# A change to a kernel

A Trainium2 kernel in raw Bass. Each change is traced through the code before it is run; then its result is given, and at the end why.

## The inputs

From the reference program:

~~~python
D_MODEL = 1024
BATCH = 1
SEQ = 2048
DEPTH = 1
DEC_BATCH = 8
DEC_SEQ = 8
PAST_LEN = 4096
PAGE_SIZE = 128
RET_HEADS = 4
RET_DK = 128
RET_DV = 128
RET_WIDTH = RET_HEADS * RET_DV
RET_CHUNK = 128
MLA_HEADS = 8
MLA_NOPE = 64
MLA_ROPE = 32
MLA_V = 64
MLA_WIDTH = MLA_HEADS * MLA_V
Q_LORA = 384
KV_LORA = 256
Q_BLOCK = 128
ROPE_BASE = 10000.0
EPS = 1e-6
N_IN = 2 * RET_HEADS * RET_DK + 2 * RET_WIDTH + Q_LORA + KV_LORA + MLA_ROPE + MLA_WIDTH + 2 * D_MODEL
kernel_name = 'retention_mla_gated_hybrid_step'
_drawn_inputs = setup_inputs
def setup_inputs(seed: int = 0) -> dict:
    key = jax.random.key(seed)
    ks = jax.random.split(key, 20)
    f32 = jnp.float32
    n_pages = PAST_LEN // PAGE_SIZE
    n_pool = (5 * DEC_BATCH * n_pages) // 4
    def nrm(k, shape, scale):
        return jax.random.normal(k, shape, f32) * scale
    x_prompt = nrm(ks[0], (BATCH, SEQ, D_MODEL), 1.0)
    x_sample = nrm(ks[1], (DEC_BATCH, DEC_SEQ, D_MODEL), 1.0)
    cache_kv_latent = nrm(ks[2], (DEPTH, n_pool, PAGE_SIZE, KV_LORA), 1.0)
    cache_k_rope = nrm(ks[3], (DEPTH, n_pool, PAGE_SIZE, MLA_ROPE), 1.0)
    state_retention = nrm(ks[4], (DEPTH, DEC_BATCH, RET_HEADS, RET_DK, RET_DV), 0.5)
    page_table = jax.random.permutation(ks[5], n_pool)[:DEC_BATCH * n_pages].reshape(DEC_BATCH, n_pages).astype(jnp.int32)
    norm_gain = 1.0 + nrm(ks[6], (DEPTH, D_MODEL), 0.02)
    w_in = nrm(ks[7], (DEPTH, D_MODEL, N_IN), D_MODEL ** -0.5)
    q_norm_gain = 1.0 + nrm(ks[8], (DEPTH, Q_LORA), 0.02)
    kv_norm_gain = 1.0 + nrm(ks[9], (DEPTH, KV_LORA), 0.02)
    w_uq = nrm(ks[10], (DEPTH, Q_LORA, MLA_HEADS * (MLA_NOPE + MLA_ROPE)), Q_LORA ** -0.5)
    w_uk = nrm(ks[11], (DEPTH, KV_LORA, MLA_HEADS, MLA_NOPE), KV_LORA ** -0.5)
    w_uv = nrm(ks[12], (DEPTH, KV_LORA, MLA_HEADS, MLA_V), KV_LORA ** -0.5)
    w_branch_ret = nrm(ks[13], (DEPTH, RET_WIDTH, D_MODEL), RET_WIDTH ** -0.5)
    w_branch_mla = nrm(ks[14], (DEPTH, MLA_WIDTH, D_MODEL), MLA_WIDTH ** -0.5)
    w_out = nrm(ks[15], (DEPTH, D_MODEL, D_MODEL), D_MODEL ** -0.5)
    final_norm_gain = 1.0 + nrm(ks[16], (D_MODEL,), 0.02)
    return {'x_prompt': x_prompt, 'x_sample': x_sample,
            'cache_kv_latent': cache_kv_latent, 'cache_k_rope': cache_k_rope,
            'state_retention': state_retention, 'page_table': page_table,
            'norm_gain': norm_gain, 'w_in': w_in, 'q_norm_gain': q_norm_gain,
            'kv_norm_gain': kv_norm_gain, 'w_uq': w_uq, 'w_uk': w_uk, 'w_uv': w_uv,
            'w_branch_ret': w_branch_ret, 'w_branch_mla': w_branch_mla, 'w_out': w_out,
            'final_norm_gain': final_norm_gain}
def setup_inputs(seed=0):
    import zlib
    import numpy as np
    out = dict(_drawn_inputs(seed))
    spreads = {}
    factors = {'cache_kv_latent': 7.208,
     'cache_k_rope': 8.0,
     'q_norm_gain': 8.0,
     'kv_norm_gain': 2.719,
     'final_norm_gain': 2.86}
    for name, (base, spread) in spreads.items():
        noise = np.random.default_rng([zlib.crc32(name.encode()), seed]).standard_normal(out[name].shape)
        drawn = base * np.exp(spread * noise) if base else spread * noise
        out[name] = __import__('jax').numpy.asarray(drawn.astype(out[name].dtype))
    for name, factor in factors.items():
        out[name] = (out[name] * factor).astype(out[name].dtype)
    return out
~~~

## The kernel

This version passes the check below. Parts that the changes do not touch are left out, as marked.

~~~python
import math
from contextlib import ExitStack
import numpy as np
import concourse.bass as bass
from concourse import mybir
F32 = mybir.dt.float32
F32R = mybir.dt.float32r
I32 = mybir.dt.int32
ALU = mybir.AluOpType
ACT = mybir.ActivationFunctionType
AX = mybir.AxisListType
ds = bass.ds
P = 128
D_MODEL, SEQ, DEC_B, DEC_T, PAST = 1024, 2048, 8, 8, 4096
# ... lines 15 to 84 left out
def front(nc, T):
# ... lines 86 to 119 left out
    with ExitStack() as ctx:
# ... lines 121 to 183 left out
        (first, consts, memset, halves, squared, squared_v, mean, rs, scaled, turned, h_his, h_los, w_his, w_los, z_mm, sig, z_v, z_a,
         p_in, p_hi, p_lo, pe_up) = (sem("a_" + x) for x in (
# ... lines 186 to 192 left out
        S = {x: sem("m_" + x) for x in names}
# ... lines 194 to 431 left out
        def _(g_):
# ... lines 433 to 446 left out
            def tile(e, k):
# ... lines 448 to 457 left out
                elif k == -2:
# ... lines 459 to 462 left out
                    g_.tensor_tensor(qk_lo[:, :, 0:w], zqk, qk_hi[:, :, 0:w].bitcast(F32), ALU.subtract).then_inc(S["qkl"], 1)
                elif k == -1:
                    done(g_, "cgh", e)
                    g_.tensor_tensor(cg_lo[:, :, 0:w], zcq, cg_hi[:, :, 0:w].bitcast(F32), ALU.subtract).then_inc(S["cgl"], 1)
# ... lines 467 to 474 left out
                elif k == (2 if sample else 3):
                    done(g_, "ah", e)
                    g_.tensor_tensor(a_lo[0:w, :, 0:w], am[0:w, :, 0:w], a_hi[0:w, :, 0:w].bitcast(F32), ALU.subtract).then_inc(S["al"], 1)
# ... lines 478 to 481 left out
                elif k == 7 and not sample:
                    done(g_, "sh", e)
                    g_.tensor_tensor(st_lo[:], st[:], st_hi[:].bitcast(F32), ALU.subtract).then_inc(S["sl"], 1)
                elif k == (29 if sample else 8):
                    done(g_, "roh", e)
                    g_.tensor_tensor(ro_lo[:, :, 0:w], zg[:, :, 0:w], ro_hi[:, :, 0:w].bitcast(F32), ALU.subtract).then_inc(S["rol"], 1)
# ... lines 488 to 510 left out
        def _(a):
# ... lines 512 to 521 left out
            def high_h(s, k):
                a.wait_ge(turned, NKT * s + min(s, 1) + k + 1)
                a.activation(h_hi[:, k, 0:ST], bk[:, turn_bank(s, k), :], ACT.Copy, scale=gain[:, k:k + 1]).then_inc(h_his, 1)
            def high_w(i):
# ... lines 526 to 530 left out
                a.activation(w_hi[:, i % 2, :, 0:m], w_raw[:, i % 2, :, 0:m], ACT.Copy).then_inc(w_his, 1)
# ... lines 532 to 536 left out
            def evict(s, c, b):
# ... lines 538 to 540 left out
                if c == PE_TILE:
                    a.wait_ge(z_mm, q + 1)
                    a.wait_ge(squared, 4 * s + 3)
                    a.activation(sg[0:m, b, 0:n], bk[m:2 * m, q % 3, 0:n], ACT.Copy).then_inc(pe_up, 1)
# ... lines 545 to 558 left out
            def copy(out, src, name):
                a.activation(out, src, ACT.Copy).then_inc(S[name], 1)
# ... lines 561 to 564 left out
            def tile(e, k):
# ... lines 566 to 589 left out
                elif k == 1:
# ... lines 591 to 595 left out
                    if sample:
                        for h in range(RH):
                            i = a.activation(kt_hi[0:w, h], grid(B4)[0:w, h], ACT.Copy, scale=GAMMA[h] ** DEC_T)
# ... lines 599 to 604 left out
                    for x in range(2):
                        i = a.activation(qs[0:w, 4 * x:4 * x + 4], bk[0:w, B2 + x, 0:4 * QD].rearrange("p (h d) -> p h d", d=QD),
                                         ACT.Copy, scale=rstd[0:w, 1:2])
# ... lines 608 to 622 left out
                if k == 3 and not sample:
# ... lines 624 to 628 left out
                    a.activation(pe_hi[:], bk[0:ROPE, B1, KL:KL + P], ACT.Copy)
                    copy(ct_hi[:, :, n % 2], bk[:, B1, 0:KL].rearrange("p (c t) -> p c t", c=KC), "cth")
                elif k == 5:
# ... lines 632 to 639 left out
                    for x in range(2):
                        out = qd_hi[0:NOPE] if sample else qt_hi[0:QD]
                        rows = slice(0, NOPE if sample else QD)
                        i = a.activation(out[:, 4 * x:4 * x + 4], bk[rows, B2 + x, 0:4 * w].rearrange("p (h t) -> p h t", t=w), ACT.Copy)
                        if sample:
                            i = a.activation(by_seq(qd_hi)[:, 4 * x:4 * x + 4], turned_rows(x), ACT.Copy)
# ... lines 646 to 656 left out
                elif k == 7 and not sample:
                    done(a, "hr", e)
                    for h in range(RH):
                        i = a.activation(os[:, h], os[:, h], ACT.Copy, scale=hr[:, h:h + 1])
                    i.then_inc(S["on"], 1)
                    if n % 2:
                        done(a, "kn", e)
                        a.activation(kn_hi[0], pairs(B2), ACT.Copy)
# ... lines 665 to 674 left out
                if sample:
                    if k >= 6 and k % 2 == 0 and (k - 6) // 2 < UNITS:
# ... lines 677 to 681 left out
                        a.activation(ss_hi, state[j % 2], ACT.Copy).then_inc(s_high, 1)
# ... lines 683 to 696 left out
            for k in range(NKT):
                a.wait_ge(turned, NKT + 1)
                a.activation(h_hi[:, k, ST:ST + NS], bk[:, 3, k * NS:(k + 1) * NS], ACT.Copy, scale=gain[:, k:k + 1]).then_inc(h_his, 1)
            load_w(2)
            for g in range(LAST):
# ... lines 702 to 709 left out
                if k is not None:
# ... lines 711 to 713 left out
                    a.activation(PIECES[k][0], piece_raw(k), ACT.Copy, scale=q_gain[:, k:k + 1] if k < QC else 1.0).then_inc(p_hi, 1)
# ... lines 715 to 718 left out
                if g == LQ + 14:
                    a.wait_ge(lq_in, 16)
                    done(a, "o", LQ_TILE - 1)
                    a.activation(ukt_hi, ukt_raw, ACT.Copy).then_inc(lq_hi, 1)
                for c in range(KC):
                    if g == LQ + 22 + 2 * c:
                        a.wait_ge(lq_made, KC)
                        a.wait_ge(st_q, 32 * LQ_TILE)
                        a.activation(ql[c][:, :, 0:NS].rearrange("p b (h t) -> p h b t", h=NH),
                                     bk[:, B0 + c].rearrange("p (h b t) -> p h b t", h=NH, b=DEC_B), ACT.Copy).then_inc(lq_oh, 1)
# ... lines 729 to 732 left out
        def _(v):
# ... lines 734 to 752 left out
            def low_h(s, k):
                v.wait_ge(h_his, NKT * s + NKT * min(s, 1) + k + 1)
                v.scalar_tensor_tensor(h_lo[:, k, 0:ST], bk[:, turn_bank(s, k), :], gain[:, k:k + 1], h_hi[:, k, 0:ST].bitcast(F32),
                                       ALU.mult, ALU.subtract).then_inc(h_los, 1)
            def low_w(i):
# ... lines 758 to 760 left out
                v.tensor_tensor(low, w_raw[:, i % 2, :, 0:m], w_hi[:, i % 2, :, 0:m].bitcast(F32),
                                ALU.subtract).then_inc(w_los, 1)
# ... lines 763 to 780 left out
            def low(out, src, hi, name):
                v.tensor_tensor(out, src, hi.bitcast(F32), ALU.subtract).then_inc(S[name], 1)
# ... lines 783 to 786 left out
            def tile(e, k):
# ... lines 788 to 801 left out
                elif k == 0:
# ... lines 803 to 817 left out
                    v.tensor_tensor(ke[0:w, 0:16], ka[0:w, 0:16], kb[0:w, 16:32], ALU.subtract)
# ... lines 819 to 821 left out
                elif k == 1:
                    done(v, "kth", e)
                    if sample:
                        for h in range(RH):
                            i = v.scalar_tensor_tensor(kt_lo[0:w, h], grid(B4)[0:w, h], GAMMA[h] ** DEC_T, kt_hi[0:w, h].bitcast(F32),
                                                       ALU.mult, ALU.subtract)
# ... lines 828 to 838 left out
                    v.tensor_tensor(x[:, :, 0, :], ra[0:w, :, 0, :], rb[0:w, :, 1, :], ALU.subtract)
# ... lines 840 to 849 left out
                elif k == 3 and not sample:
                    done(v, "cth", e)
                    v.tensor_tensor(pe_lo[:], bk[0:ROPE, B1, KL:KL + P], pe_hi[:].bitcast(F32), ALU.subtract)
# ... lines 853 to 863 left out
                elif k == 5:
# ... lines 865 to 867 left out
                    for x in range(2):
                        i = v.tensor_tensor(out[:, 4 * x:4 * x + 4], bk[rows, B2 + x, 0:4 * w].rearrange("p (h t) -> p h t", t=w),
                                            hi[:, 4 * x:4 * x + 4].bitcast(F32), ALU.subtract)
                        if sample:
                            i = v.tensor_tensor(by_seq(qd_lo)[:, 4 * x:4 * x + 4], turned_rows(x),
                                                by_seq(qd_hi)[:, 4 * x:4 * x + 4].bitcast(F32), ALU.subtract)
# ... lines 874 to 883 left out
                elif k == 7 and not sample:
                    if n % 2:
                        done(v, "knh", e)
                        done(v, "red", e)
                        v.tensor_tensor(kn_lo[0], pairs(B2), kn_hi[0].bitcast(F32), ALU.subtract)
# ... lines 889 to 895 left out
                if sample:
                    if k >= 6 and k % 2 == 0 and (k - 6) // 2 < UNITS:
                        j = (k - 6) // 2
                        v.wait_ge(s_high, j + 1)
                        v.tensor_tensor(ss_lo, state[j % 2], ss_hi.bitcast(F32), ALU.subtract).then_inc(s_low, 1)
# ... lines 901 to 936 left out
            for k in range(NKT):
                v.wait_ge(h_his, 2 * NKT)
                v.scalar_tensor_tensor(h_lo[:, k, ST:ST + NS], bk[:, 3, k * NS:(k + 1) * NS], gain[:, k:k + 1],
                                       h_hi[:, k, ST:ST + NS].bitcast(F32), ALU.mult, ALU.subtract).then_inc(h_los, 1)
            for g in range(LAST):
# ... lines 942 to 949 left out
                if k is not None:
# ... lines 951 to 953 left out
                    v.scalar_tensor_tensor(PIECES[k][1], piece_raw(k), q_gain[:, k:k + 1] if k < QC else 1.0, PIECES[k][0].bitcast(F32),
                                           ALU.mult, ALU.subtract).then_inc(p_lo, 1)
# ... lines 956 to 962 left out
                if g == LQ + 15:
                    v.wait_ge(lq_hi, 1)
                    v.tensor_tensor(ukt_lo, ukt_raw, ukt_hi.bitcast(F32), ALU.subtract).then_inc(lq_lo, 1)
                for c in range(KC):
                    if g == LQ + 23 + 2 * c:
                        v.wait_ge(lq_oh, c + 1)
                        v.tensor_tensor(ql[c][:, :, NS:2 * NS].rearrange("p b (h t) -> p h b t", h=NH),
                                        bk[:, B0 + c].rearrange("p (h b t) -> p h b t", h=NH, b=DEC_B),
                                        ql[c][:, :, 0:NS].rearrange("p b (h t) -> p h b t", h=NH).bitcast(F32),
                                        ALU.subtract).then_inc(lq_ol, 1)
# ... lines 973 to 1188 left out
def attend_paged(nc, T, ident, head, uv, ol):
# ... lines 1190 to 1192 left out
    with ExitStack() as ctx:
# ... lines 1194 to 1217 left out
        S = {x: sem("p_" + x) for x in groups + units + seqs + thirds}
# ... lines 1219 to 1295 left out
        def _(g):
# ... lines 1297 to 1309 left out
            def values_low(b, u, j):
# ... lines 1311 to 1317 left out
                g.tensor_tensor(nat[t % 3][1][0:rows, 0:n], src, nat[t % 3][0][0:rows, 0:n].bitcast(F32), ALU.subtract).then_inc(S["nl"], 1)
# ... lines 1319 to 1330 left out
        def _(a):
            a.wait_ge(consts, 48)
            def keys_high(b, u, j):
# ... lines 1334 to 1338 left out
                a.activation(rt[s][:, 0:rw], bk[:, 2, 0:rw], ACT.Copy, scale=flip[:, 0:1]).then_inc(S["lth"], 1)
                for c in range(2):
                    third(a, "tq", b, j, 1 + c)
                    a.activation(lt[s][0][:, c, 0:w], bk[:, c, 0:w], ACT.Copy).then_inc(S["lth"], 1)
# ... lines 1343 to 1353 left out
            def probs_high(b, u, m):
# ... lines 1355 to 1358 left out
                if m + 1 < NU:
                    a.activation(pt[s][:, :, :, 0:NS].rearrange("p g k q -> p k g q"),
                                 bk[:, 5].rearrange("p (k g q) -> p k g q", k=G, g=2), ACT.Copy).then_inc(S["pth"], 1)
                else:
                    a.activation(pt[s][0:DEC_T, 0, 0, 0:NS], bk[0:DEC_T, 5, 0:NS], ACT.Copy).then_inc(S["pth"], 1)
            def values_high(b, u, j):
                third(a, "tq", b, j, 2)
                grp(a, "pv", b, j - 3)
                a.activation(nat[j % 3][0][:], lat[:, u, j * G:(j + 1) * G], ACT.Copy).then_inc(S["nha"], 1)
            def low_rows(b, u, j):
# ... lines 1369 to 1372 left out
                a.activation(low_q[:, s, 0:w], bk[64:128, 3 + s, 0:w], ACT.Copy).then_inc(S["low"], 1)
            keys_high(0, 0, 0)
            for t in range(N + LAG + 2):
# ... lines 1376 to 1378 left out
                if b == DEC_B - 2:
                    a.wait_ge(uv_in, 16)
                    a.activation(uv[:, 0], uv_raw, ACT.Copy).then_inc(uv_high, 1)
                if b is not None:
                    grp(a, "pv", b, NG)
                    seq(a, "of", b - 1)
                    a.activation(oc[:], bk[:, 6, 0:KL], ACT.Copy).then_inc(S["oc"], 1)
# ... lines 1386 to 1395 left out
        def _(v):
# ... lines 1397 to 1399 left out
            def keys_low(b, u, j):
# ... lines 1401 to 1406 left out
                for c in range(2):
                    third(v, "lth", b, j, 1 + c)
                    v.tensor_tensor(lt[s][1][:, c, 0:w], bk[:, c, 0:w], lt[s][0][:, c, 0:w].bitcast(F32), ALU.subtract).then_inc(S["ltl"], 1)
# ... lines 1410 to 1416 left out
            def probs_low(b, u, m):
                s = side(u, m)
                unit(v, "pth", b, m)
                if m + 1 < NU:
                    low, high = (pt[s][:, :, :, e * NS:e * NS + NS].rearrange("p g k q -> p k g q") for e in (1, 0))
                    v.tensor_tensor(low, bk[:, 5].rearrange("p (k g q) -> p k g q", k=G, g=2), high.bitcast(F32),
                                    ALU.subtract).then_inc(S["ptl"], 1)
                else:
                    v.tensor_tensor(pt[s][0:DEC_T, 0, 0, NS:2 * NS], bk[0:DEC_T, 5, 0:NS], pt[s][0:DEC_T, 0, 0, 0:NS].bitcast(F32),
                                    ALU.subtract).then_inc(S["ptl"], 1)
# ... lines 1427 to 1464 left out
            def result(b):
                seq(v, "of", b)
                seq(v, "fin", b - 1)
                if b == DEC_B - 1:
                    v.wait_ge(uv_high, 1)
                    v.tensor_tensor(uv[:, 1], uv_raw, uv[:, 0].bitcast(F32), ALU.subtract).then_inc(uv_low, 1)
# ... lines 1471 to 1479 left out
                v.tensor_tensor(low, own[:], high.bitcast(F32), ALU.subtract).then_inc(S["fin"], 1)
# ... lines 1481 to 1581 left out
def attend(nc, T, early, ident, head, vt0, w_raw, uv, ol):
# ... lines 1583 to 1587 left out
    with ExitStack() as ctx:
# ... lines 1589 to 1606 left out
        S = {x: sem("t_" + x) for x in CR}
        zin = [sem(f"t_zin{u}") for u in range(2)]
        vin, ready = [sem(f"t_vin{u}") for u in range(2)], sem("t_ready")
        gate_in, made, gated, ao_h, ao_l, ao_st, ro_in, first_in, joined, opened = (sem("t_" + x) for x in "gate_in made gated ao_h ao_l ao_st ro_in first_in joined opened".split())
# ... lines 1611 to 1682 left out
        def _(g):
# ... lines 1684 to 1691 left out
            def split(i):
# ... lines 1693 to 1696 left out
                g.tensor_tensor(w[1], w_raw[:], w[0].bitcast(F32), ALU.subtract).then_inc(w_low, 1)
# ... lines 1698 to 1714 left out
        def _(a):
            def step(r, g, first, mid, last):
                def high(j):
# ... lines 1718 to 1721 left out
                    a.activation(pt[:, c % 4, 0:n, 0], bk[:, 5 + c % 2, 0:n * P].rearrange("p (m q) -> p m q", q=P),
                                 ACT.Copy).then_inc(S["hi"], 1)
# ... lines 1724 to 1740 left out
                def out_copy():
# ... lines 1742 to 1745 left out
                    a.activation(ot[:, n % 2], bk[:, 7].rearrange("p (e x q) -> p e x q", e=2, x=2)[:, :, 1], ACT.Copy).then_inc(S["oc"], 1)
# ... lines 1747 to 1763 left out
            def sample_gate():
                a.wait_ge(gated, 2)
                a.activation(ao_hi.bitcast(F32R), ao, ACT.Copy).then_inc(ao_h, 1)
# ... lines 1767 to 1769 left out
        def _(v):
            def step(r, g, first, mid, last):
                def low(j):
# ... lines 1773 to 1775 left out
                    v.tensor_tensor(pt[:, c % 4, 0:n, 1], bk[:, 5 + c % 2, 0:n * P].rearrange("p (m q) -> p m q", q=P),
                                    pt[:, c % 4, 0:n, 0].bitcast(F32), ALU.subtract).then_inc(S["lo"], 1)
# ... lines 1778 to 1823 left out
            def sample_gate():
                v.wait_ge(gate_in, 16)
                v.wait_ge(made, 1)
                for e in range(2):
                    r = slice(VD * e, VD * e + VD)
                    v.tensor_tensor(ao[r], bk[r, 7].rearrange("p (a e t) -> p a e t", a=NH // 2, e=2)[:, :, e], gm[r], ALU.mult).then_inc(gated, 1)
                v.wait_ge(ao_h, 1)
                v.tensor_tensor(ao_lo.bitcast(F32R), ao, ao_hi, ALU.subtract).then_inc(ao_l, 1)
# ... lines 1832 to 1838 left out
        def _(p):
# ... lines 1840 to 1845 left out
            def step(r, g, first, mid, last):
# ... lines 1847 to 1858 left out
                def turn(j):
                    c = NGR * g + j
                    group_done(p, "ex", r, g, j)
                    group_done(p, "lo", r, g, j - 2)
                    for m in range(groups(g)[j][4]):
                        i = p.transpose(bk[:, 5 + c % 2, m * P:(m + 1) * P], prob[:, g % 2, j, m * P:(m + 1) * P], ident[:])
                    i.then_inc(S["tp"], 1)
                def values(g, j):
                    u = g % PAIR // HS
                    c = NGR * g + j
                    _, e, t, k0, n = groups(g)[j]
                    group_done(p, "lo", r, g, j)
                    if j == 0:
                        step_done(p, "ad", r, g - 1)
                        if r == 0 and g == 0:
                            p.wait_ge(gated, 2)
                        if g % HS == 0:
                            p.wait_ge(vin[u], 16 * (r + g // PAIR + 1))
                    for m in range(n):
                        i = p.matmul(bk[:, 7, 2 * P * e:2 * P * (e + 1)], vt[u][:, k0 + m], pt[:, c % 4, m].rearrange("p x q -> p (x q)"),
                                     start=(k0 + m == 0), stop=(k0 + m == t))
                    if j == NGR - 1:
                        i.then_inc(S["pv"], 1)
                if first:
                    scores(0)
                    scores(1)
                if mid:
                    turn(0)
                    turn(1)
                if first:
                    scores(2)
                if last:
                    values(g - 1, 3)
                    values(g - 1, 4)
                if mid:
                    turn(2)
                if first:
                    scores(3)
                    scores(4)
                if mid:
                    turn(3)
                    values(g, 0)
                    turn(4)
                    values(g, 1)
                    values(g, 2)
                if mid and not first:
                    p.wait_ge(added, 1)
                    p.transpose(bk[:, 0, 0:P], den[:], ident[:]).then_inc(flipped, 1)
            over(p, step, sample_gate)
def merge(nc, T, wr, wm, wo_hi, ro0, gm):
    W = 2 * P
    WL = W + NS
    DC = D_MODEL // P
    FC = 4
    NB = SEQ // W
    with ExitStack() as ctx:
        sb, ps, sem = kit(nc, ctx)
        def pair(name, shape):
            return sb(name + "_hi", shape, F32R), sb(name + "_lo", shape, F32R)
        fgain = sb("y_fgain", [P, D_MODEL])
        half = sb("y_half", [P, 1])
        wo_hi[0].append(sb("y_wo", [P, 2 * D_MODEL], F32R))
        wo = [[t[:].rearrange("p (a n) -> p a n", a=2) for t in x] for x in wo_hi]
        xs = sb("y_x", [P, 2, 2, D_MODEL])
        ro_hi, ro_lo = pair("y_ro", [P, FC, WL])
        oa = sb("y_oa", [P, FC, W])
        ao_hi, ao_lo = pair("y_ao", [P, FC, WL])
        scale, oa_l = ao_lo[:, :, 0:W].bitcast(F32), ao_hi[:, :, 0:W].bitcast(F32)
        mg, mm = sb("y_mg", [P, 2, 2, WL]), sb("y_mm", [P, 2, 2, WL])
        junk = mm[:].rearrange("p a e t -> p (a e t)")[:, 0:D_MODEL]
        m_hi, m_lo = pair("y_m", [P, DC, WL])
        ss, ms, rstd = sb("y_ss", [P, 1]), sb("y_ms", [P, 1]), sb("y_rstd", [P, 1])
        bk = ps("y_bank", [P, 8, 512])
        per = dict(whole=1, opened=1, gated=1, aoh=1, aol=1, br=DC, mul=DC, add=DC, mh=DC, ml=DC, y=4, res=4, sq=2, mean=2, rs=2, fin=2)
        CR = {k: 2 * n for k, n in per.items()}
        S = {k: sem("y_" + k) for k in per}
        gained, wh, wl, halved = (sem("y_" + x) for x in "gained wh wl halved".split())
        wload = [sem(f"y_wl{x}") for x in range(2)]
        main_in, x_in, x_dec = sem("y_main"), [sem(f"y_x_in{x}") for x in range(2)], sem("y_x_dec")
        main_dec = sem("y_main_dec")
# ... lines 1939 to 1945 stand in the diff
            return WL if n == NB - 1 else W
        def cols(n):
            return slice(n * W, n * W + width(n))
        def tiles(n):
            out = [(0, P, xs[:, n % 2, 0]), (1, P, xs[:, n % 2, 1])]
            if n == NB - 1:
                out.append((2, NS, xs[0:NS, 1 - n % 2, 0]))
            return out
        def bank(n, k):
            return 2 + k % 4 if n else (k + 6) % 8
        def branch_bank(n, k, e):
            if n == NB - 1:
                return bk[:, 2 + 2 * (k % 2) + e, 0:WL]
            return bk[:, bank(n, k), e * W:(e + 1) * W]
        def branch_banks(n, k):
            if n == NB - 1:
                return bk[:, 2 + 2 * (k % 2):4 + 2 * (k % 2), 0:WL]
            return bk[:, bank(n, k)].rearrange("p (e t) -> p e t", e=2)
        @block.sync
        def _(sp):
            for k in per:
                sp.sem_inc(S[k], CR[k])
            def weights(i):
                c = 2 * i
                src = "w_out"
                sp.dma_start(xs[:, i % 2], T[src][c * P:(c + 2) * P, :].rearrange("(a p) n -> p a n", p=P)).then_inc(wload[i % 2], 16)
            def main(n):
                c = cols(n)
                w = width(n)
                if n:
                    at(sp, "br", n - 1, DC - 1)
                for x, t in enumerate((ro_hi, ro_lo) if n else ()):
                    sp.dma_start(t[:, :, 0:w].bitcast(F32), T["ROT"][x, :, c].rearrange("(k p) t -> p k t", p=P)).then_inc(main_in, 16)
                p0 = slice(n * W, n * W + W)
                parts = T["OAP"].rearrange("(k e) (x v) t -> x e v k t", e=2, x=2)
                for x, dst in enumerate((oa[:], oa_l) if n else ()):
                    for e in range(2):
                        sp.dma_start(dst[VD * e:VD * e + VD], parts[x, e, :, :, p0]).then_inc(main_in, 16)
                for e in range(2):
                    each = T["RINV"].rearrange("(k e) t -> e k t", e=2)[e:e + 1, :, p0]
                    sp.dma_start(scale[VD * e:VD * e + VD], each.to_broadcast([VD, FC, W])).then_inc(main_in, 16)
                if n:
                    sp.dma_start(gm, T["zT"][GM0:MG0, p0].rearrange("(k p) t -> p k t", p=P)).then_inc(main_in, 16)
                if w == WL:
                    for x, t in enumerate((ao_hi, ao_lo)):
                        sp.dma_start(t[:, :, W:WL].bitcast(F32), T["AOT"][x].rearrange("(k p) t -> p k t", p=P)).then_inc(main_dec, 16)
            def load_x(n):
                u = n % 2
                if n >= 2:
                    sp.wait_ge(stored[u], 32 * (n // 2))
                sp.dma_start(xs[:, u], T["x_prompt"][n * W:(n + 1) * W, :].rearrange("(a p) d -> p a d", p=P)).then_inc(x_in[u], 16)
            def load(n):
                c = cols(n)
                if n:
                    load_x(n)
                for k in range(DC):
                    if k >= 2 or n:
                        at(sp, "mul", n, k - 2)
                    for e in range(2):
                        rows = MG0 + e * D_MODEL + k * P
                        sp.dma_start(mg[:, k % 2, e, 0:width(n)], T["zT"][rows:rows + P, c]).then_inc(mg_in[k % 2], 16)
                    if n == 0 and k < 2:
                        weights(2 + k)
                if n == 0:
                    sp.dma_start(fgain[:], T["final_norm_gain"].to_broadcast([P, D_MODEL])).then_inc(gained, 16)
                    sp.wait_ge(wl, 2)
                    load_x(0)
                if n < NB - 1:
                    main(n + 1)
                else:
                    sp.wait_ge(stored[1 - n % 2], 32 * (n // 2 + 1))
                    sp.dma_start(xs[0:NS, 1 - n % 2, 0], T["x_sample"]).then_inc(x_dec, 16)
            main(0)
            for n in range(NB):
                load(n)
        @block.gpsimd
        def _(g):
            g.memset(half[:], -0.5).then_inc(halved, 1)
            g.wait_ge(halved, 1)
            for n in range(NB):
                w = width(n)
                for k in range(DC):
                    at(g, "mul", n, k)
                    m = mm[:, k % 2, 0, 0:w]
                    g.tensor_tensor(m, m, mm[:, k % 2, 1, 0:w], ALU.add).then_inc(S["add"], 1)
                    at(g, "mh", n, k)
                    g.tensor_tensor(m_lo[:, k, 0:w], m, m_hi[:, k, 0:w].bitcast(F32), ALU.subtract).then_inc(S["ml"], 1)
                for a, p, _ in tiles(n):
                    at(g, "mean", n, a)
                    g.tensor_tensor(rstd[0:p, :], ms[0:p, :], half[0:p, :], ALU.pow).then_inc(S["rs"], 1)
        @block.scalar
        def _(a_):
            def gated(n):
# ... lines 2039 to 2055 stand in the diff
                    a_.wait_ge(S["sq"], 2 * n + (a + CR["sq"]))
                    a_.activation(junk[0:p], x, ACT.Square,
                                  accum_out=ss[0:p, :]).then_inc(S["sq"], 1)
                    at(a_, "fin", n, a)
                    if a < 2:
                        a_.dma_start(T["y_p"][n * W + a * P:n * W + (a + 1) * P, :], x).then_inc(stored[u], 16)
                    else:
                        a_.dma_start(T["y_s"], x).then_inc(stored[1 - u], 16)
                    if a == 0 and n + 1 < NB:
                        gated(n + 1)
            a_.wait_ge(stored[0], 16 * NB + 16)
            a_.wait_ge(stored[1], 16 * NB)
        @block.vector
        def _(v):
            def gated(n):
                v.wait_ge(main_in, 144 * n + 32)
                at(v, "aol", n - 1)
                if n:
                    v.tensor_tensor(oa[:], oa[:], oa_l, ALU.add).then_inc(S["whole"], 1)
                    at(v, "whole", n - 1)
                    v.tensor_tensor(gm, oa[:], gm, ALU.mult).then_inc(S["opened"], 1)
                    at(v, "opened", n - 1)
                v.tensor_tensor(gm, gm, scale, ALU.mult).then_inc(S["gated"], 1)
                at(v, "aoh", n)
                v.tensor_tensor(ao_lo[:, :, 0:W], gm, ao_hi[:, :, 0:W].bitcast(F32), ALU.subtract).then_inc(S["aol"], 1)
            gated(0)
            for n in range(NB):
                w, u = width(n), n % 2
                for k in range(DC):
                    v.wait_ge(mg_in[k % 2], 128 * n + 32 * (k // 2 + 1))
# ... lines 2086 to 2095 stand in the diff
                        v.wait_ge(x_dec, 16)
                    for e in range(2):
                        at(v, "y", n, 2 * a + e)
                        half_x = x[:, e * 512:(e + 1) * 512]
                        v.tensor_tensor(half_x, half_x, bk[0:p, 6 + e], ALU.add).then_inc(S["res"], 1)
                    at(v, "sq", n, a)
                    v.wait_ge(S["rs"], 2 * n + (a + CR["rs"]))
                    v.tensor_scalar(ms[0:p, :], ss[0:p, :], 1.0 / D_MODEL, EPS, ALU.mult, ALU.add).then_inc(S["mean"], 1)
                    at(v, "rs", n, a)
                    v.wait_ge(gained, 16)
                    v.scalar_tensor_tensor(x, x, rstd[0:p, :], fgain[0:p, :], ALU.mult, ALU.mult).then_inc(S["fin"], 1)
                    if a == 0 and n + 1 < NB:
                        gated(n + 1)
        @block.tensor
        def _(pe):
            for n in range(NB):
                w = width(n)
                if n:
                    pe.wait_ge(main_in, 144 * n + 32)
                if w == WL:
                    pe.wait_ge(main_dec, 32)
                def branch(k, e):
                    wt = wm if e else wr
                    hi, lo = (ao_hi, ao_lo) if e else (ro_hi, ro_lo) if n else (ro0[:, 0], ro0[:, 1])
                    d = slice(k * P, (k + 1) * P)
                    for c in range(FC):
                        i = three(pe, branch_bank(n, k, e), wt[0][:, c, d], wt[1][:, c, d],
                                  hi[:, c, 0:w], lo[:, c, 0:w], c == 0, c == FC - 1)
                    return i
                ahead = 0 if n else DC
                for k in range(ahead):
                    branch(k, 0)
                for k in range(DC):
                    if k >= ahead:
                        at(pe, "mul", n, k - (2 if w == WL else 4))
                        branch(k, 0)
                    if k == 0:
                        at(pe, "aol", n)
                    branch(k, 1).then_inc(S["br"], 1)
                if n == 0:
                    at(pe, "mul", 0, 1)
                for a, p, _ in tiles(n):
                    t = slice(a * P, a * P + p)
                    for e in range(2):
                        pe.wait_ge(S["res"], 4 * n + (2 * a + e - 2 + 1 + CR["res"]))
                        for k in range(DC):
                            if n == 0 and a == 0 and e == 0 and k in (4, 6):
                                pe.wait_ge(wl, k // 2 - 1)
                            if a == 0 and e == 0:
                                at(pe, "ml", n, k)
                            i = three(pe, bk[0:p, 6 + e], m_hi[:, k, t], m_lo[:, k, t], wo[0][k // 2][:, k % 2, e * 512:(e + 1) * 512],
                                      wo[1][k // 2][:, k % 2, e * 512:(e + 1) * 512], k == 0, k == DC - 1)
                        i.then_inc(S["y"], 1)
def hybrid_step(nc, T):
    for name, shape in (("zT", (N_IN, NT)), ("PE", (2, ROPE, SEQ)), ("QT", (NH, 2, QD, SEQ)), ("QS", (2, NOPE, NH, NS)), ("QL", (DEC_B, P, 2, P)), ("QR", (ROPE, 2, DEC_B * NS)),
                        ("KT", (NH, 2, NOPE, SEQ)), ("VS", (SEQ, NH, 2 * VD)), ("ROT", (2, RH * RD, NT)),
                        ("OAP", (NH, 2 * VD, SEQ)), ("RINV", (NH, SEQ)), ("AOT", (2, NH * VD, NS)), ("LAT", (DEC_B, PAST, KL)), ("PEK", (DEC_B, PAST, ROPE))):
        T[name] = nc.dram_tensor("between_" + name, shape, F32).ap()
    front(nc, T)
    with ExitStack() as ctx:
        sb, _, _ = kit(nc, ctx)
        def pair(name, shape):
            return sb(name + "_hi", shape, F32R), sb(name + "_lo", shape, F32R)
        ident = sb("k_ident", [P, P])
        head = [sb("k_" + x, [P, SEQ], F32R) for x in "kt_hi kt_lo qt_hi qt_lo".split()]
        uv, ol = sb("k_uv", [P, 2, 2, NH * VD], F32R), sb("k_ol", [P, 2, 2, NH, NS], F32R)
        attend_paged(nc, T, ident, head, uv, ol)
        vt0, w_raw = sb("k_vt", [P, SEQ], F32R), sb("k_raw", [P, 1, D_MODEL])
        wr, wm = pair("y_wr", [P, 4, D_MODEL]), pair("y_wm", [P, 4, D_MODEL])
        out = [[head[2 * i + x][:].rearrange("p (a n) -> p a n", a=2) for i in range(2)] for x in range(2)]
        early = [([t[:, c:c + 1] for t in w], src, c) for w, src in ((wr, "w_ret"), (wm, "w_mla")) for c in range(4)]
        early += [([out[x][c // 2][:, c % 2:c % 2 + 1] for x in range(2)], "w_out", c) for c in range(4)]
        attend(nc, T, early, ident, head, vt0, w_raw, uv, ol)
        uv_flat, ol_flat = uv[:].rearrange("p x c n -> p (x c n)"), ol[:].rearrange("p x c h t -> p (x c h t)")
        merge(nc, T, wr, wm, [[head[0], head[2], vt0], [head[1], head[3], uv_flat, ol_flat]],
              ol_flat.rearrange("p (x k t) -> p x k t", x=2, k=4), w_raw[:, 0].rearrange("p (k t) -> p k t", k=4))
OUTS = (("y_p", (SEQ, D_MODEL), (1, SEQ, D_MODEL)), ("y_s", (NS, D_MODEL), (DEC_B, DEC_T, D_MODEL)),
        ("lat_p", (SEQ, KL), (1, 1, SEQ, KL)), ("pe_p", (SEQ, ROPE), (1, 1, SEQ, ROPE)),
        ("st_p", (RH, RD, RD), (1, 1, RH, RD, RD)),
        ("lat_s", (NS, KL), (1, DEC_B, DEC_T, KL)), ("pe_s", (NS, ROPE), (1, DEC_B, DEC_T, ROPE)),
# ... lines 2176 to 2203 left out
~~~

## The check

Each version is built for the chip and then run in the instruction-level simulator with its race detector on. The run must end, and the outputs must be finite and agree with the reference within bounds. A version can fail by a data race, a semaphore race, a deadlock, NaN or inf, wrong values, a read of memory that it has not written, or a refusal by the build. The simulator fills memory that was never written with NaN and refuses most reads of bytes that still belong to an earlier tile.

## Change 1, to the kernel above

~~~diff
--- before.py
+++ after.py
@@ -1939,7 +1939,6 @@
         mg_in = [sem(f"y_mg_in{x}") for x in range(2)]
         stored = [sem(f"y_st{x}") for x in range(2)]
         block = ctx.enter_context(nc.Block())
-        split_at = {1: 2, 3: 3}
         def at(eng, name, n, k=0):
             eng.wait_ge(S[name], per[name] * n + (k + 1 + CR[name]))
         def width(n):
@@ -2039,17 +2038,19 @@
                 at(a_, "gated", n)
                 at(a_, "br", n - 1, DC - 1)
                 a_.activation(ao_hi[:, :, 0:W], gm, ACT.Copy).then_inc(S["aoh"], 1)
+            def out_high(i):
+                a_.wait_ge(wload[i % 2], 16)
+                a_.activation(wo[0][i], xs[:, i % 2], ACT.Copy).then_inc(wh, 1)
             gated(0)
+            out_high(2)
             for n in range(NB):
                 w, u = width(n), n % 2
                 for k in range(DC):
+                    if n == 0 and k == 1:
+                        out_high(3)
                     at(a_, "add", n, k)
                     at(a_, "y", n - 1, 3)
                     a_.activation(m_hi[:, k, 0:w], mm[:, k % 2, 0, 0:w], ACT.Copy).then_inc(S["mh"], 1)
-                    if n == 0 and k in split_at:
-                        i = split_at[k]
-                        a_.wait_ge(wload[i % 2], 16)
-                        a_.activation(wo[0][i], xs[:, i % 2], ACT.Copy).then_inc(wh, 1)
                 for a, p, x in tiles(n):
                     at(a_, "res", n, 2 * a + 1)
                     at(a_, "ml", n, DC - 1)
@@ -2086,10 +2087,9 @@
                     at(v, "br", n, k)
                     at(v, "ml", n, k - 2)
                     v.tensor_tensor(mm[:, k % 2, :, 0:w], branch_banks(n, k), mg[:, k % 2, :, 0:w], ALU.mult).then_inc(S["mul"], 1)
-                    if n == 0 and k in split_at:
-                        i = split_at[k]
-                        v.wait_ge(wh, i - 1)
-                        v.tensor_tensor(wo[1][i], xs[:, i % 2], wo[0][i].bitcast(F32), ALU.subtract).then_inc(wl, 1)
+                for i in (2, 3) if n == 0 else ():
+                    v.wait_ge(wh, i - 1)
+                    v.tensor_tensor(wo[1][i], xs[:, i % 2], wo[0][i].bitcast(F32), ALU.subtract).then_inc(wl, 1)
                 v.wait_ge(x_in[u], 16 * (n // 2) + 16)
                 for a, p, x in tiles(n):
                     if a == 2:
~~~

### Trace

1. The diff, hunk by hunk.
 - Hunk 1 removes the dict `split_at`.
 - Hunk 2 (scalar) adds `out_high(i)`, which waits `wload[i % 2]`, copies `xs[:, i % 2]` into `wo[0][i]` and increments `wh`. It is called with 2 after `gated(0)`, and with 3 at the head of trip n=0, k=1. The old calls stood after the `mh` copy of k=1 (i=2) and of k=3 (i=3).
 - Hunk 3 (vector) takes the subtract into `wo[1][i]` (`wh` waited, `wl` incremented) out of trips k=1 and k=3. Both now run after all eight `mul` trips of n=0, before the `x_in` wait.

2. Names and syntax. Both visible users of `split_at` are removed along with it. `for i in (2, 3) if n == 0 else ():` parses as a loop over the conditional's value, so n≥1 makes no trips. `out_high` copies [P, 2, 1024] to [P, 2, 1024] with the same operands as before, F32 SBUF into F32R SBUF on the scalar engine. There is no new shape or allocation.

3. Do the weights arrive under the waits? `main(0)` on sync skips every `if n:` part and issues only the two RINV loads (w is W). `load(0)` at k=0 has no wait, because `if k >= 2 or n` is false; it issues two `mg` loads and then `weights(2)` into `xs[:, 0]`, incrementing `wload[0]` by 16. At k=1, again with no wait, `weights(3)` goes into `xs[:, 1]` and increments `wload[1]` by 16. Each of these semaphores gets one DMA, so 16 is the full count, which the Trainium skill (DMA: Bandwidth & Descriptors) takes as all data landed. Neither wait depends on a `mul`, so the earlier scalar position cannot starve sync.

4. Could scalar block vector and close a cycle? Vector's `gated(0)` increments `gated` and waits `aoh`. Scalar's `gated(0)` waits `gated` and issues `aoh` before `out_high(2)`, and vector then issues `aol`. Its wait for `br` of n=-1 is met by the initial `sp.sem_inc(S[k], CR[k])`: 8·(-1)+8+16 = 16 = CR. In trip k=0 scalar waits `add` 0, which needs `mul` 0, which needs `br` 0, and that needs `aol` 0. None of those needs `wh` or `wl`. At k=1 `out_high(3)` waits only on the DMA of step 3. The chain is free.

5. The vector loop without the splits. `mul` k waits `mg_in`, `br` k and `ml` k-2. PE at n=0 has `ahead = DC`, so it runs all `branch(k, 0)`, waits `aol`, then runs `branch(k, 1)` for k=0..7 with no `mul` wait. The banks are (k+6)%8 = 6,7,0,1,2,3,4,5, one each. At k=7 vector needs `br` 7 and `ml` 5; `ml` 5 needs `mh` 5 from scalar, and `mh` 5 needs only `add` 5 and the initial `y` count. The loop therefore reaches its end without `wl`.

6. Does anyone need `wl` before vector gets there? PE waits `at(pe, "mul", 0, 1)`, then in the first y group waits `wl` ≥ 1 at k=4 and ≥ 2 at k=6. By then PE has issued every `br`, so vector's remaining trips need nothing more from PE. Sync waits `mul` k-2, at most 5, inside its k loop, then `wl` ≥ 2, then runs `load_x(0)`. Vector waits `x_in[0]` ≥ 16 only after both subtracts, so the order is `wl`=2, `load_x(0)`, `x_in`. Had the subtracts stood after the `x_in` wait this would be a cycle; the line `v.wait_ge(x_in[u], 16 * (n // 2) + 16)` follows them. No deadlock here.

7. Who overwrites `xs` under the longer-lived raw weights? `xs[:, 0]` is read by the vector subtract for i=2 now later than before. Its next writer is `load_x(0)`, behind `sp.wait_ge(wl, 2)`. `xs[:, 1]` is next written by `load_x(1)` in `load(1)`, later on the same sync queue and so behind the same wait. Each scalar read precedes its `wh` increment, and vector waits `wh` 1 and 2 before raising `wl` to 1 and 2. Both reads are covered.

8. The targets `wo[0][2]` and `wo[0][3]`. These are `vt0` and the appended `y_wo`. Does the earlier write meet a reader? In `merge` the branch matmuls use `wr`, `wm`, `ro0`, `ro_*` and `ao_*`; `gm` is `w_raw`. None is `vt0` or `y_wo`. Reads in `attend` belong to the earlier stage, whose printed `values` matmuls sit in its own context. Its tail is left out, but `merge` already starts at once with DMAs into its new buffers and a load of `RINV`; the printed lines give no outstanding access to `vt0`. This does not prove the hidden tail, and leaves a small residue.

9. The targets `wo[1][2]` and `wo[1][3]`. These are `uv_flat` and `ol_flat`. The second is also `ro0`: 2·4·256 = 2048 floats per partition, the whole of `ol_flat`. Could the subtract destroy `ro0` before PE has read it? Vector writes it only after the `br` 7 wait. PE issued all `branch(k, 0)` before the first `br`, and the skill's TensorE page states that matmuls start and complete in program order. The move to later widens this margin. Had the low half moved early, ahead of every `br` wait, this would have been the failure; the diff keeps it late.

10. PE reads of the converted weights. `wo[..][2]` is read at c-pair k=4,5 after `wl` ≥ 1, and `wo[..][3]` at k=6,7 after `wl` ≥ 2. Since `wl` i follows `wh` i, the high halves are covered transitively. Later groups e=1 and a=1 follow on the same engine. `wh` is incremented by scalar alone and `wl` by vector alone, each in engine order, so thresholds 1 and 2 are unambiguous.

11. PSUM and the other buffers after the move. PE may write y into bank 6 while vector reads banks 0 to 5 for `mul` 2..7; banks 6 and 7 were released by the `mul` 0,1 wait. The subtracts touch only SBUF. `mm` slots are still guarded by `ml` k-2 and `m_hi` by `add`, none by `wl`. The scalar `Square` into `junk` still waits `res` and `ml` 7, and `res` now follows the subtracts.

12. Weighing. No wait was lost, and every threshold matches its single producer. The riskiest new access is the early scalar write of `vt0`, closed within `merge` by the absence of any reader before `pe.wait_ge(wl, k // 2 - 1)`. The aliased `ol_flat` write is closed by `at(v, "br", n, k)` at k=7. The forecast is a pass, with the unseen end of `attend` as the remaining doubt.

Verdict before the run: it passes the check (chance of passing: 94 in 100).

### Result

The version passed the check. It also gave the right result on a Trainium2 chip.

## Why change 1 passed

A near version failed with a data race:

~~~text
RaceCondition: Single-core race (core 0)
WRITE(k_ol) without proper synchronization with prior op READ(k_ol) which is PE instruction #12043, but this WRITE is only synchronized with PE instructions through #11956.
Prior Instruction I-32706 :  PE Matmult out=[dt.float32@y_bank_set+2560:[[4096, 128], [1, 256]]] in=[dt.float32r@k_ol_set:[[2048, 128], [1, 256]], dt.float32r@y_wr_lo_set+896:[[4096, 128], [1, 128]]] start_tensor_calc=False stop_tensor_calc=False tile_size=(128, 128) tile_position=(0, 0) 
[cut]
~~~

From that version to this one:

~~~diff
--- before.py
+++ after.py
@@ -2039,12 +2039,14 @@
                 at(a_, "br", n - 1, DC - 1)
                 a_.activation(ao_hi[:, :, 0:W], gm, ACT.Copy).then_inc(S["aoh"], 1)
-            for i in (2, 3):
+            def out_high(i):
                 a_.wait_ge(wload[i % 2], 16)
                 a_.activation(wo[0][i], xs[:, i % 2], ACT.Copy).then_inc(wh, 1)
-                if i == 2:
-                    gated(0)
+            gated(0)
+            out_high(2)
             for n in range(NB):
                 w, u = width(n), n % 2
                 for k in range(DC):
+                    if n == 0 and k == 1:
+                        out_high(3)
                     at(a_, "add", n, k)
                     at(a_, "y", n - 1, 3)
@@ -2079,7 +2081,4 @@
                 v.tensor_tensor(ao_lo[:, :, 0:W], gm, ao_hi[:, :, 0:W].bitcast(F32), ALU.subtract).then_inc(S["aol"], 1)
             gated(0)
-            for i in (2, 3):
-                v.wait_ge(wh, i - 1)
-                v.tensor_tensor(wo[1][i], xs[:, i % 2], wo[0][i].bitcast(F32), ALU.subtract).then_inc(wl, 1)
             for n in range(NB):
                 w, u = width(n), n % 2
@@ -2089,4 +2088,7 @@
                     at(v, "ml", n, k - 2)
                     v.tensor_tensor(mm[:, k % 2, :, 0:w], branch_banks(n, k), mg[:, k % 2, :, 0:w], ALU.mult).then_inc(S["mul"], 1)
+                for i in (2, 3) if n == 0 else ():
+                    v.wait_ge(wh, i - 1)
+                    v.tensor_tensor(wo[1][i], xs[:, i % 2], wo[0][i].bitcast(F32), ALU.subtract).then_inc(wl, 1)
                 v.wait_ge(x_in[u], 16 * (n // 2) + 16)
                 for a, p, x in tiles(n):
~~~

The place most easily broken is `v.tensor_tensor(wo[1][i], ...)` for i=3. `wo[1][3]` is `ol_flat`, that is `k_ol`, and `ro0` is a view of the same 2·4·256 = 2048 floats. At n=0 PE reads `ro0` in every `branch(k, 0)`.

Here the subtract follows all eight `mul` trips, so vector has passed `at(v, "br", n, k)` for k=0 to 7. PE issues all eight `branch(k, 0)` before the first `branch(k, 1).then_inc(S["br"], 1)`. The Trainium skill (TensorE: Matmul & The Clock Gate) says matmuls complete in program order, so these reads are over.

The near version had the two subtracts straight after vector's `gated(0)`, before any `br` wait of the loop. Its message names a WRITE of `k_ol` against a PE READ, #12043, while the write is ordered only through #11956. The matmul fits `branch(7, 0)`: `y_wr_lo` +896 is k=7 (7·128), and output +2560 is bank 5, which is (7+6)%8. The rule is in the code: with no drain or barrier between them, an overwrite of an aliased buffer by another engine must wait, directly or through other engines, on an increment that fires only once its last reader is complete. In the near version vector's `wh` and `wl` say nothing about these PE reads. This version also gave the right result on the chip.

The trace in hindsight. Step 9 decided it: it found `ol_flat` to be `ro0`, counted 2048 floats, and named an early low half as "the failure", which is the near version's race. Step 6 rightly places both subtracts before the `x_in` wait, so `wl` reaches 2 and `load_x(0)` can follow. Step 8 rested on the left-out tail of `attend` for the earlier write of `vt0`; the simulator pass settles that doubt for the check, and the chip gave the right result.

To carry over. When a write is moved earlier or later in a kernel that reuses buffers through views, resolve the target to its base tensor and find, before the write, what shows the last read of every alias complete: a wait on an increment that fires only then, or a drain or barrier that covers that read.
